# A change to a kernel

A Trainium2 kernel in raw Bass. Each change is traced through the code before it is run; then its result is given, and at the end why.

## The inputs

From the reference program:

~~~python
D_MODEL = 1024
BATCH = 1
SEQ = 256
DEPTH = 1
HEAD_DIM = 64
MOBA_HEADS = 8
MOBA_BLOCK = 256
MOBA_TOPK = 3
MOBA_Q_CHUNK = 16
SWA_Q_HEADS = 8
SWA_KV_HEADS = 2
SWA_WINDOW = 128
MEM_LEN = 256
XATTN_HEADS = 4
XATTN_HEAD_DIM = 128
N_GROUPS = 4
EXPERTS_PER_GROUP = 8
EXPERT_TOPK = 2
D_EXPERT = 256
RMS_EPS = 1e-6
NEG = -1e30
MOBA_WIDTH = MOBA_HEADS * HEAD_DIM
SWA_Q_WIDTH = SWA_Q_HEADS * HEAD_DIM
SWA_KV_WIDTH = SWA_KV_HEADS * HEAD_DIM
IN_SPLITS = (MOBA_WIDTH, MOBA_WIDTH, MOBA_WIDTH,
             SWA_Q_WIDTH, SWA_KV_WIDTH, SWA_KV_WIDTH,
             D_MODEL, D_MODEL)
IN_WIDTH = sum(IN_SPLITS)
kernel_name = "hybrid_moba_swa_gated_hiermoe"
_drawn_inputs = setup_inputs
def setup_inputs(seed: int = 0) -> dict:
    key = jax.random.key(seed)
    ks = jax.random.split(key, 24)
    L, D = DEPTH, D_MODEL
    f32 = jnp.float32
    nrm = lambda k, shape, fan_in: jax.random.normal(k, shape, f32) * (fan_in ** -0.5)
    gain = lambda k, shape: 1.0 + 0.02 * jax.random.normal(k, shape, f32)
    return {
        "x": jax.random.normal(ks[0], (BATCH, SEQ, D), f32),
        "mem": jax.random.normal(ks[1], (BATCH, MEM_LEN, D), f32),
        "mix_norm_g": gain(ks[2], (L, D)),
        "w_in": nrm(ks[3], (L, D, IN_WIDTH), D),
        "moba_out_w": nrm(ks[4], (L, MOBA_WIDTH, D), MOBA_WIDTH),
        "swa_out_w": nrm(ks[5], (L, SWA_Q_WIDTH, D), SWA_Q_WIDTH),
        "swa_sinks": 0.5 * jax.random.normal(ks[6], (L, SWA_Q_HEADS), f32),
        "mix_out_w": nrm(ks[7], (L, D, D), D),
        "xattn_norm_g": gain(ks[8], (L, D)),
        "mem_norm_g": gain(ks[9], (L, D)),
        "xattn_wq": nrm(ks[10], (L, D, XATTN_HEADS * XATTN_HEAD_DIM), D),
        "xattn_wkv": nrm(ks[11], (L, D, 2 * XATTN_HEADS * XATTN_HEAD_DIM), D),
        "xattn_wo": nrm(ks[12], (L, XATTN_HEADS * XATTN_HEAD_DIM, D), XATTN_HEADS * XATTN_HEAD_DIM),
        "ffn_norm_g": gain(ks[13], (L, D)),
        "router_group_w": nrm(ks[14], (L, D, N_GROUPS), D),
        "router_group_b": 0.01 * jax.random.normal(ks[15], (L, N_GROUPS), f32),
        "router_expert_w": nrm(ks[16], (L, D, N_GROUPS * EXPERTS_PER_GROUP), D),
        "router_expert_b": 0.01 * jax.random.normal(ks[17], (L, N_GROUPS * EXPERTS_PER_GROUP), f32),
        "expert_w_gate": nrm(ks[18], (L, N_GROUPS, EXPERTS_PER_GROUP, D, D_EXPERT), D),
        "expert_w_up": nrm(ks[19], (L, N_GROUPS, EXPERTS_PER_GROUP, D, D_EXPERT), D),
        "expert_w_down": nrm(ks[20], (L, N_GROUPS, EXPERTS_PER_GROUP, D_EXPERT, D), D_EXPERT),
        "final_norm_g": gain(ks[21], (D,)),
    }
def setup_inputs(seed=0):
    import zlib
    import numpy as np
    out = dict(_drawn_inputs(seed))
    spreads = {}
    factors = {'xattn_norm_g': 8.0,
     'mem_norm_g': 8.0,
     'router_group_b': 200.0,
     'router_expert_b': 42.488,
     'final_norm_g': 20.814,
     'ffn_norm_g': 8.0}
    for name, (base, spread) in spreads.items():
        noise = np.random.default_rng([zlib.crc32(name.encode()), seed]).standard_normal(out[name].shape)
        drawn = base * np.exp(spread * noise) if base else spread * noise
        out[name] = __import__('jax').numpy.asarray(drawn.astype(out[name].dtype))
    for name, factor in factors.items():
        out[name] = (out[name] * factor).astype(out[name].dtype)
    return out
~~~

## The kernel

This version passes the check below. Parts that the changes do not touch are left out, as marked.

~~~python
from contextlib import ExitStack
import concourse.bass as bass
from concourse import mybir
P = 128
def hybrid_layer(nc, x, mem, mix_norm_g, w_in, moba_out_w, swa_out_w, swa_sinks, mix_out_w, xattn_norm_g,
                 mem_norm_g, xattn_wq, xattn_wkv, xattn_wo, ffn_norm_g, router_group_w, router_group_b,
                 router_expert_w, router_expert_b, expert_w_gate, expert_w_up, expert_w_down,
                 final_norm_g, out):
    F32, F32R = mybir.dt.float32, mybir.dt.float32r
    I32, U32 = mybir.dt.int32, mybir.dt.uint32
    ALU, ACT, AX = mybir.AluOpType, mybir.ActivationFunctionType, mybir.AxisListType
    T, D = x.shape[1], x.shape[2]
    TT, KD = T // P, D // P
# ... lines 14 to 20 stand in the diff
    KF = FE // P
    WIN = 32
    QE = P // WIN
    QUADS = NE // QE
    ROUNDS = T // WIN
    EPS, NEG, BIG = 1e-6, -1e30, -3e38
    UNLISTED = 1000
    CW = 256
    HK = 4
    SK = T + WINDOW
    win = w_in[0].rearrange("(k p) n -> p k n", p=P)
    wkv = xattn_wkv[0].rearrange("(k p) n -> p k n", p=P)
    wq = xattn_wq[0].rearrange("(k p) n -> p k n", p=P)
    wmix = mix_out_w[0].rearrange("(k p) n -> p k n", p=P)
    wa = moba_out_w[0].rearrange("(k p) n -> p k n", p=P)
    wb = swa_out_w[0].rearrange("(k p) n -> p k n", p=P)
    wo = xattn_wo[0].rearrange("(k p) n -> p k n", p=P)
    def both_halves(w, col):
# ... lines 39 to 61 left out
    NW, NS = 3, 3
    GU_CHUNKS, MOE_CHUNKS = KD, KD + KF * 2
    BODY_QUADS = 4
    BODIES, BODY_CHUNKS = QUADS // BODY_QUADS, BODY_QUADS * MOE_CHUNKS
    SLOTS = 24
    LAST_QUAD = BODY_QUADS - 1
# ... lines 68 to 82 left out
    with ctx:
# ... lines 84 to 163 left out
        fin_rows = sb("fin_rows", [P, TT, D], F32, slot_at[0])
# ... lines 165 to 193 left out
        ident = sb("ident", [P, P], F32)
# ... lines 195 to 198 left out
        mean_sq = sb("mean_sq", [P, 4 + 1, TT, 2], F32)
        mean_eps, rnorm = (sb(n, [P, 4 + 1, TT], F32) for n in ("mean_eps", "rnorm"))
        mhalf = sb("mhalf", [P, TT], F32)
# ... lines 202 to 213 left out
        PJ, SC, PT, PO = ([ctx.enter_context(nc.psum_tensor(f"{n}{i}", [P, 512], F32)) for i in range(2)]
                          for n in ("proj", "score", "probt", "attno"))
        LOGIT, LISTED, COUNTS = SC[0], SC[1], PT[0]
        ACC = ((PO[0], PJ[1]), (PO[1], PT[1]))
        HID_T, SEL_T = PT[0][:, 0:KF * P], SC[1][:, 0:T]
        NT_BANKS = (PT[0], PT[1], SC[0], SC[1])
        NT_BANKS3 = (SC[0], SC[1], PT[1], PO[1])
        def sem(name):
            return ctx.enter_context(nc.semaphore(name))
        x_in = [sem(f"x_in{t}") for t in range(TT)]
# ... lines 224 to 226 left out
        w_in_sem = [sem(f"w_loaded{i}") for i in range(NW)]
# ... lines 228 to 235 left out
        sq_done, ms_done, rs_done, xn_done, row_ps, row_set = (
            sem(n) for n in ("sq_done", "ms_done", "rs_done", "xn_done", "row_ps", "row_set"))
# ... lines 238 to 240 left out
                             "mix_hi", "mix_lo"))
        sig_done, mg_part, mg_sum, mg_hi, mg_lo = (
            sem(n) for n in ("sig_done", "mg_part", "mg_sum", "mg_hi", "mg_lo"))
        xscale_set = sem("xscale_set")
        xs_ps, xs_max, xs_exp, xs_inv, xs_norm, xpt_ps, xpt_act, xpt_dve, xpv_ps, ox_hi, ox_lo = (
            sem(n) for n in ("xs_ps", "xs_max", "xs_exp", "xs_inv", "xs_norm", "xpt_ps", "xpt_act", "xpt_dve",
                             "xpv_ps", "ox_hi", "ox_lo"))
        h3_act, h3_dve, r_ew, r_weight, r_posm, r_slots, w_step, logits_ps = (
            sem(n) for n in ("h3_act", "h3_dve", "r_ew", "r_weight", "r_posm", "r_slots", "w_step", "logits_ps"))
        r_step, r_top, r_exp, r_mask, pos_ps, trips_set = (
            sem(n) for n in ("r_step", "r_top", "r_exp", "r_mask", "pos_ps", "trips_set"))
        sel_made, gather_ps, moe_x_sb, selT_ps, selT_sb, chunk_used, silu_done, hid_done = (
            sem(n) for n in ("sel_made", "gather_ps", "moe_x_sb", "selT_ps", "selT_sb", "chunk_used",
                             "silu_done", "hid_done"))
        hidT_ps, hidT_sb, y_act, y_dve, y0_ps = (
            sem(n) for n in ("hidT_ps", "hidT_sb", "y_act", "y_dve", "y0_ps"))
        slots_moved = sem("slots_moved")
        xg_done, res_copied = sem("xg_done"), sem("res_copied")
# ... lines 259 to 265 stand in the diff
        STEPS = HEADS + 3
        FIRST_UNDER = 6
        XS_BANKS = (SC[0], SC[1], PO[0], PO[1])
        UNITS = 2 * PAIRS
        def s_max_count(j):
            return 2 * min(j + 1, PAIRS) + 4 * max(j + 1 - PAIRS, 0)
        def s_exp_count(j):
            return 4 * min(j + 1, PAIRS) + 5 * max(j + 1 - PAIRS, 0)
        @block.sync
        def _(sp):
            def load_half(g):
                if g >= NW:
                    sp.wait_ge(lo_done, g - NW + 1)
                sp.dma_start(w_raw[:, g % NW], halves[g]).then_inc(w_in_sem[g % NW], 16)
            def load_whole(i, body):
                q, c = divmod(i, MOE_CHUNKS)
                s, e0 = slot_of_chunk(i), (body * BODY_QUADS + q) * QE
                if c < GU_CHUNKS:
# ... lines 284 to 287 left out
                sp.dma_start(slots[s][:].unsqueeze(1), src).then_inc(moe_in[s], 16)
            def load_half_rows(c, s, e0, arrived):
                kh, e = divmod(c, QE)
                dst = slots[s][:].rearrange("p (j n) -> p j n", j=2)
                sp.dma_start(dst[:, 0:1], wg_v[kh, :, e0 + e:e0 + e + 1, :]).then_inc(arrived, 16)
                sp.dma_start(dst[:, 1:2], wu_v[kh, :, e0 + e:e0 + e + 1, :]).then_inc(arrived, 16)
            def load_down_pair(c, s, e0, arrived):
                kt, pair = divmod(c - GU_CHUNKS, 2)
                dst = slots[s][:].rearrange("p (e d) -> p e d", e=2)
                for i in range(2):
                    e = e0 + 2 * pair + i
                    sp.dma_start(dst[:, i:i + 1], wd_v[kt, :, e:e + 1, :]).then_inc(arrived, 16)
            def load_first(i):
                if i >= MOE_CHUNKS:
                    load_whole(i, 0)
                elif i < GU_CHUNKS:
                    load_half_rows(i, i, 0, first_in[i])
                else:
                    load_down_pair(i, i, 0, first_in[i])
            def load_last(c):
                s, e0 = slot_of_chunk(LAST_QUAD * MOE_CHUNKS + c), NE - QE
                if c < GU_CHUNKS:
                    load_half_rows(c, s, e0, last_in[c])
                elif c < GU_CHUNKS + 2:
                    load_down_pair(c, s, e0, last_in[c])
                else:
                    half = c - GU_CHUNKS - 2
                    sp.dma_start(slots[s][:].rearrange("p (e d) -> p e d", e=QE),
                                 wd_v[1, :, e0:e0 + QE, half * 512:(half + 1) * 512]).then_inc(last_in[c], 16)
            for t in range(TT):
# ... lines 318 to 325 stand in the diff
            sp.dma_start(wr[:, :, NG:NG + NE], router_expert_w[0].rearrange("(k p) n -> p k n", p=P))\
                .then_inc(wr_in, 16)
            prefetched = 0
            for g in range(NW, NH):
                load_half(g)
                if g >= 12 and g % 3 == 0 and prefetched < 8:
                    load_first(prefetched)
                    prefetched += 1
                if g == 2 * at["merge"] + 2:
                    sp.wait_ge(pv_ps, UNITS)
                    load_first(8)
                if g in (2 * at["kx"] + 4, 2 * at["kx"] + 6):
                    sp.wait_ge(mg_lo, 4)
                    load_first(9 + (g - 2 * at["kx"] - 4) // 2)
                if g in (2 * V1 + 3, 2 * V1 + 4):
                    sp.wait_ge(half_done, 2 * last["qx"] + 2)
                    load_first(11 + g - 2 * V1 - 3)
            assert prefetched == 8
            sp.wait_ge(half_done, 2 * V1 + 2)
            load_first(13)
            load_first(14)
            sp.wait_ge(xpt_ps, XH)
            load_first(15)
            sp.wait_ge(lo_done, NH)
            load_first(16)
            load_first(17)
            for b in range(NS):
                sp.wait_ge(half_done, NH - NS + b + 1)
                load_first(18 + b)
            sp.wait_ge(logits_ps, 1)
            load_first(21)
            load_first(22)
            sp.wait_ge(xg_done, 2 * TT)
            sp.wait_ge(res_copied, 1)
            load_first(23)
            LAST = LAST_QUAD * MOE_CHUNKS
            for i in range(SLOTS, LAST):
                sp.wait_ge(chunk_used, user_before(i))
                load_whole(i, 0)
            sp.wait_ge(trips_set, 1)
            turns = sp.value_load(trips[0:1, 0:1], min_val=BODIES - 1, max_val=BODIES * ROUNDS - 1)
            with sp.Fori(0, turns) as turn:
                for i in range(LAST, LAST + BODY_CHUNKS):
                    sp.wait_ge(chunk_used, turn * BODY_CHUNKS + user_before(i))
                    load_whole(i % BODY_CHUNKS, (turn + i // BODY_CHUNKS) % BODIES)
            for c in range(MOE_CHUNKS):
                sp.wait_ge(chunk_used, turns * BODY_CHUNKS + user_before(LAST + c))
                load_last(c)
# ... lines 374 to 384 stand in the diff
            pool.memset(ident[:], 0.0).then_inc(c_misc, 1)
            pool.memset(mean_sq[:], 0.0)
            pool.memset(ones[:], 1.0).then_inc(c_ones, 1)
            pool.wait_ge(c_misc, 1)
            pool.affine_select(out=ident[:], in_=ident[:], compare_op=ALU.not_equal, fill=1.0, base=0,
                               pattern=[[-1, P]], channel_multiplier=1).then_inc(c_ident, 1)
            pool.memset(mhalf[:], -0.5).then_inc(c_misc, 1)
            for kind in range(2):
                pool.iota(dist[:, kind, 0:P], [[1, P]], base=0, channel_multiplier=-1,
                          allow_small_or_imprecise_dtypes=True).then_inc(c_misc, 1)
                pool.iota(dist[:, kind, P:SK], [[1, T]], base=-P, channel_multiplier=-1,
                          allow_small_or_imprecise_dtypes=True).then_inc(c_misc, 1)
            pool.wait_ge(c_misc, 6)
            for kind in range(2):
                pool.affine_select(out=dist[:, kind, 0:P], in_=dist[:, kind, 0:P], compare_op=ALU.is_ge,
                                   fill=NEG, base=0, pattern=[[-1, P]], channel_multiplier=1).then_inc(c_misc, 1)
                pool.affine_select(out=dist[:, kind, P:SK], in_=dist[:, kind, P:SK], compare_op=ALU.is_ge,
# ... lines 402 to 415 left out
            def inverse_root(n):
                for t in range(TT):
                    pool.wait_ge(ms_done, 2 * n + t + 1)
                    pool.tensor_tensor(rnorm[:, n, t:t + 1], mean_eps[:, n, t:t + 1], mhalf[:, 0:1], ALU.pow)\
                        .then_inc(rs_done, 1)
            inverse_root(0)
            pool.wait_ge(c_gain, 2)
            pool.wait_ge(wr_in, 32)
            pool.tensor_tensor(wrg[:], wr[:], gains[:, X3_NORM].unsqueeze(2).broadcast_to([P, KD, NG + NE]),
                               ALU.mult).then_inc(c_misc, 1)
            inverse_root(MEM_NORM)
            for j in range(UNITS):
                pool.wait_ge(s_inv, j + 1)
                for tt in range(TT):
                    cols = slice(0, P) if tt == 0 else slice(P, SK)
                    for hh in range(2):
                        i = 2 * tt + hh
                        pool.tensor_scalar(scores[:, j % 2, hh, cols], scores[:, j % 2, hh, cols],
                                           rinv[:, j % 2, i:i + 1], 1.0, ALU.mult, ALU.mult).then_inc(s_norm, 1)
            inverse_root(X2_NORM)
            for h in range(XH):
                pool.wait_ge(xs_inv, h + 1)
                for tt in range(TT):
                    pool.tensor_scalar(xprob[:, h, tt], xprob[:, h, tt], xinv[:, h, tt:tt + 1], 1.0,
                                       ALU.mult, ALU.mult).then_inc(xs_norm, 1)
            inverse_root(X3_NORM)
            written = 0
            def then(op):
                nonlocal written
                op.then_inc(w_step, 1)
                written += 1
                pool.wait_ge(w_step, written)
            pool.wait_ge(r_ew, 1)
            for t in range(TT):
                pool.tensor_scalar(wfirst[:, t], iota_e[:], e_idf[:, t, 0:1], ew[:, 0, t:t + 1], ALU.is_equal,
                                   ALU.mult).then_inc(w_step, 1)
                written += 1
# ... lines 453 to 459 stand in the diff
            for i, g in enumerate((mem_norm_g, xattn_norm_g, ffn_norm_g)):
                act.dma_start(g_rows[i * KD:(i + 1) * KD, :], g[0].rearrange("(k p) -> k p", p=P)).then_inc(gain_in, 16)
            act.wait_ge(c_misc, 2)
            act.wait_ge(c_ones, 1)
            act.activation(xscale[:, 0:1], mhalf[:, 0:1], ACT.Square)
            act.dma_start(sink_row[:], swa_sinks).then_inc(small_in, 16)
            act.dma_start(br[:, 0:NG], router_group_b).then_inc(small_in, 16)
            act.dma_start(br[:, NG:NG + NE], router_expert_b).then_inc(small_in, 16)
            def squares(n, src, t, half, junk=xn):
                cols = slice(half * 512, (half + 1) * 512)
                act.activation(junk[:, t, cols], src, ACT.Square, scale=float(D) ** -0.5,
                               accum_out=mean_sq[:, n, t, half:half + 1]).then_inc(sq_done, 1)
            def whole_squares(n, rows, t):
                act.activation(xn[:, t], rows[:, t], ACT.Square, scale=float(D) ** -0.5,
                               accum_out=mean_sq[:, n, t, 0:1]).then_inc(sq_done, 1)
            def row_squares(n, rows, t, half):
                act.activation(PO[0][:], rows[:, t, half * 512:(half + 1) * 512], ACT.Square, scale=float(D) ** -0.5,
                               accum_out=mean_sq[:, n, t, half:half + 1]).then_inc(sq_done, 1)
                act.wait_ge(sq_done, 5 + 4 * (n - X2_NORM) + 2 * half + t)
            def unit_hi(n, hi, u):
                act.wait_ge(nt_ps, 4 * n + u + 1)
                for i in range(2):
                    k = 2 * u + i
                    op = act.activation(hi[:, k], NT_BANKS[u][:, i * T:(i + 1) * T], ACT.Copy,
                                        scale=gains[:, n, k:k + 1])
                op.then_inc(nt_hi, 1)
            def split_hi(g):
                if g >= NH:
                    return
                act.wait_ge(w_in_sem[g % NW], 16 * (g // NW + 1))
# ... lines 490 to 492 left out
            def evacuate(c):
                k, i, src = kinds[c], kinds[:c].count(kinds[c]), PJ[c % 2]
                two = src[:].rearrange("p (a n) -> p a n", a=2)
                act.wait_ge(half_done, 2 * c + 2)
                if k == "va":
                    for t in range(TT):
                        act.wait_ge(rs_done, t + 1)
                        op = act.activation(va[:, t, i * CW:(i + 1) * CW], src[:, t * CW:(t + 1) * CW], ACT.Copy,
                                            scale=rnorm[:, 0, t:t + 1])
# ... lines 502 to 508 left out
            def exponentials(j):
                b = j % 2
                act.wait_ge(s_max, s_max_count(j))
                for tt in range(TT):
                    cols = slice(0, P) if tt == 0 else slice(P, SK)
                    for hh in range(2):
                        i = 2 * tt + hh
                        act.activation(scores[:, b, hh, cols], scores[:, b, hh, cols], ACT.Exp,
# ... lines 517 to 519 left out
            def prob_out(j):
# ... lines 521 to 523 left out
                for hh in range(2):
                    act.activation(probT[:, hh], PT[hh][:, 0:SK], ACT.Copy).then_inc(pt_sb, 1)
# ... lines 526 to 528 left out
            act.wait_ge(x_in[0], 16)
# ... lines 530 to 535 left out
            act.wait_ge(w_in_sem[0], 16)
            act.activation(w_hi[0][:, 2:4], w_raw[:, 0, 2:4], ACT.Copy).then_inc(hi_done, 1)
            act.wait_ge(w_in_sem[1], 16)
# ... lines 539 to 542 left out
            act.wait_ge(x_in[1], 16)
            whole_squares(0, xres, 1)
            for c in range(FIRST_UNDER):
# ... lines 546 to 549 left out
                if c == 0:
                    act.wait_ge(mem_in, 16)
                    act.wait_ge(sq_done, TT)
                    for t in range(TT):
                        whole_squares(MEM_NORM, mem_raw, t)
# ... lines 555 to 569 left out
            for u in range(4):
                unit_hi(MEM_NORM, memT_hi, u)
# ... lines 572 to 594 left out
            for m in range(4):
                step(at["mix"] + m)
                if m:
                    unit_hi(X2_NORM, h2T_hi, m - 1)
            step(last["kx"])
            unit_hi(X2_NORM, h2T_hi, 3)
# ... lines 601 to 603 left out
            for half in range(2):
                for t in range(TT):
                    row_squares(X2_NORM, xres, t, half)
# ... lines 607 to 609 left out
            def xexponentials(h):
                act.wait_ge(xs_max, 2 * h + 2)
                for tt in range(TT):
                    act.activation(xprob[:, h, tt], XS_BANKS[h][:, tt * T:(tt + 1) * T], ACT.Exp,
                                   scale=xscale[:, tt:tt + 1], bias=xnmax[:, h, tt:tt + 1],
# ... lines 615 to 625 left out
            for h in range(XH):
                if h % 2 == 0:
# ... lines 628 to 630 left out
                    act.activation(xpT[:, 0], PT[0][:], ACT.Copy).then_inc(xpt_act, 1)
# ... lines 632 to 636 left out
            def h3_out(u):
                act.wait_ge(nt_ps, 4 * X3_NORM + u + 1)
# ... lines 639 to 642 left out
            for t in range(TT):
                row_squares(X3_NORM, xres, t, 0)
            h3_out(2)
            act.wait_ge(ev_dve, evac_count(NC - 1))
            for t in range(TT):
                row_squares(X3_NORM, xres, t, 1)
            for t in range(TT):
                act.wait_ge(rs_done, 2 * X3_NORM + t + 1)
                for h in range(2):
                    runs = slice(h * RUN, (h + 1) * RUN)
                    src = xres[:, t].rearrange("p (q r) -> p r q", r=KD)[:, runs]
                    dst = xg[:, t].rearrange("p (r q) -> p r q", r=KD)[:, runs]
                    act.activation(dst, src, ACT.Copy, scale=rnorm[:, X3_NORM, t:t + 1]).then_inc(xg_done, 1)
# ... lines 656 to 659 left out
            for t in range(TT):
                act.activation(e2[:, t:t + 1], e_top[:, t, 1:2], ACT.Exp, bias=e_neg[:, t:t + 1]).then_inc(r_exp, 1)
            def expert_quad(n):
                act.wait_ge(chunk_used, n * MOE_CHUNKS + GU_CHUNKS)
                act.activation(hid[:], PJ[0][:, 0:FE], ACT.Silu).then_inc(silu_done, 1)
                act.wait_ge(hidT_ps, n + 1)
                act.activation(hidT[:], HID_T.rearrange("p (k s) -> p k s", k=KF), ACT.Copy).then_inc(hidT_sb, 1)
                act.wait_ge(y0_ps, n + 1)
                act.activation(y0_sb[:], SC[0][:], ACT.Copy).then_inc(y_act, 1)
            for q in range(LAST_QUAD):
                expert_quad(q)
            act.wait_ge(trips_set, 1)
            turns = act.value_load(trips[0:1, 0:1], min_val=BODIES - 1, max_val=BODIES * ROUNDS - 1)
            with act.Fori(0, turns) as turn:
                for q in range(LAST_QUAD, LAST_QUAD + BODY_QUADS):
                    expert_quad(turn * BODY_QUADS + q)
            expert_quad(turns * BODY_QUADS + LAST_QUAD)
# ... lines 677 to 688 stand in the diff
                dve.wait_ge(sq_done, sq_count(n, t))
                dve.tensor_scalar(mean_eps[:, n, t:t + 1], mean_sq[:, n, t, 0:1], mean_sq[:, n, t, 1:2], EPS,
                                  ALU.add, ALU.add).then_inc(ms_done, 1)
            def normalise(n, src, tiles=range(TT)):
                for t in range(TT):
                    means(n, t)
                for t in tiles:
                    dve.wait_ge(rs_done, 2 * n + t + 1)
                    dve.tensor_scalar(xn[:, t], src[:, t], rnorm[:, n, t:t + 1], None, ALU.mult).then_inc(xn_done, 1)
            def unit_lo(n, hi, lo, u):
                dve.wait_ge(nt_hi, 4 * n + u + 1)
                for i in range(2):
                    k = 2 * u + i
                    op = dve.scalar_tensor_tensor(out=lo[:, k], in0=NT_BANKS[u][:, i * T:(i + 1) * T],
                                                  scalar=gains[:, n, k:k + 1], in1=hi[:, k].bitcast(F32),
                                                  op0=ALU.mult, op1=ALU.subtract)
                op.then_inc(nt_lo, 1)
# ... lines 706 to 711 left out
            def bias_and_max(j):
# ... lines 713 to 716 left out
                for hh in range(2):
                    h = 2 * (j % PAIRS) + hh
                    dve.scalar_tensor_tensor(out=scores[:, b, hh], in0=dist[:, int(swa)], scalar=2.0 ** -(h + 1),
                                             in1=SC[hh][:, 0:SK], op0=ALU.mult, op1=ALU.add).then_inc(s_bias, 1)
                dve.wait_ge(s_bias, 2 * j + 2)
                for tt in range(TT):
                    cols = slice(0, P) if tt == 0 else slice(P, SK)
                    dve.tensor_reduce(nmax[:, b, tt], scores[:, b, :, cols], axis=AX.X, op=ALU.max,
                                      negate=True).then_inc(s_max, 1)
                if swa:
# ... lines 727 to 732 left out
                    dve.tensor_tensor(sink_arg[:, b].rearrange("p (t h) -> p t h", t=2), nmax[:, b],
                                      sinks[:, h:h + 2].unsqueeze(1).broadcast_to([P, 2, 2]), ALU.add)\
                        .then_inc(s_max, 1)
            sunk = [0]
            def inverse_sums(j):
                b = j % 2
                dve.wait_ge(s_exp, s_exp_count(j))
                if j >= PAIRS:
                    dve.tensor_tensor(rsum[:, b], rsum[:, b], sink_exp[:, b], ALU.add).then_inc(c_sink, 1)
# ... lines 742 to 748 left out
            def evacuate(c):
                k, i, src = kinds[c], kinds[:c].count(kinds[c]), PJ[c % 2]
# ... lines 751 to 758 left out
                elif k == "kvb":
# ... lines 760 to 763 left out
                    for t in range(TT):
                        op = dve.tensor_scalar(vb[:, t], src[:, T + t * P:T + (t + 1) * P], rnorm[:, 0, t:t + 1], None,
# ... lines 766 to 771 left out
            def part_lo(g, part):
                cols = slice(2 * part, 2 * part + 2)
                dve.wait_ge((hi_part, hi_done)[part], g + 1)
                dve.tensor_tensor(w_lo[g][:, cols], w_raw[:, g, cols], w_hi[g][:, cols].bitcast(F32), ALU.subtract)\
# ... lines 776 to 785 left out
            for t in range(TT):
                means(0, t)
            for c in range(FIRST_UNDER):
# ... lines 789 to 803 left out
                if c == 1:
                    normalise(MEM_NORM, mem_raw)
# ... lines 806 to 819 left out
            for u in range(4):
                unit_lo(MEM_NORM, memT_hi, memT_lo, u)
# ... lines 822 to 825 left out
            for m in range(4):
# ... lines 827 to 831 left out
                dve.tensor_tensor(ga, ga, PJ[c % 2][:].rearrange("p (a n) -> p a n", a=2), ALU.mult)\
# ... lines 833 to 837 left out
                dve.tensor_tensor(gb, gb, PT[c % 2][:].rearrange("p (a n) -> p a n", a=2), ALU.mult)\
# ... lines 839 to 841 left out
                dve.tensor_tensor(ga, ga, gb, ALU.add).then_inc(mg_sum, 1)
            def add_residual(src, col):
                dst = xres[:, :, col:col + CW]
                dve.tensor_tensor(dst, dst, src[:].rearrange("p (t n) -> p t n", t=TT), ALU.add).then_inc(ev_dve, 1)
# ... lines 846 to 851 left out
            for c in range(at["mix"], last["mix"] + 1):
                step(c)
                dve.wait_ge(half_done, 2 * c + 2)
                add_residual(PJ[c % 2], (c - at["mix"]) * CW)
                if c > at["mix"]:
                    unit_lo(X2_NORM, h2T_hi, h2T_lo, c - at["mix"] - 1)
            step(last["kx"])
            unit_lo(X2_NORM, h2T_hi, h2T_lo, 3)
            step(at["vx"])
            for t in range(TT):
                means(X2_NORM, t)
            step(at["qx"])
            dve.wait_ge(rs_done, 2 * (X2_NORM + 1))
            dve.tensor_scalar(xscale[:], rnorm[:, X2_NORM], XSCALE, None, ALU.mult).then_inc(xscale_set, 1)
# ... lines 866 to 891 left out
            for h in range(XH):
                if h % 2:
# ... lines 894 to 896 left out
                    dve.tensor_copy(xpT[:, 1], PT[1][:]).then_inc(xpt_dve, 1)
# ... lines 898 to 903 left out
            def h3_out(u):
                dve.wait_ge(nt_ps, 4 * X3_NORM + u + 1)
                dve.tensor_copy(h3T[u][:], NT_BANKS3[u][:].rearrange("p (k q) -> p k q", k=2))\
                    .then_inc(h3_dve, 1)
            for m in range(4):
                c, half = at["xo"] + m // 2, m % 2
                dve.wait_ge(half_done, 2 * c + half + 1)
                add_residual((PT if half else PJ)[c % 2], m * CW)
# ... lines 912 to 914 left out
            for t in range(TT):
                means(X3_NORM, t)
# ... lines 917 to 927 left out
            dve.wait_ge(rs_done, 2 * (X3_NORM + 1))
            dve.wait_ge(logits_ps, 1)
            for t in range(TT):
                mark([t], dve.scalar_tensor_tensor(out=g_log[:, t, 0:NG], in0=LOGIT[:, t * 64:t * 64 + NG],
                                                   scalar=rnorm[:, X3_NORM, t:t + 1], in1=br_all[:, 0:NG],
                                                   op0=ALU.mult, op1=ALU.add))
# ... lines 934 to 936 left out
            for t in range(TT):
                dve.scalar_tensor_tensor(out=logit[:, t], in0=LOGIT[:, t * 64 + NG:t * 64 + NG + NE],
                                         scalar=rnorm[:, X3_NORM, t:t + 1], in1=br_all[:, NG:NG + NE],
                                         op0=ALU.mult, op1=ALU.add)
# ... lines 941 to 949 left out
            mark(both_tiles, dve.scalar_tensor_tensor(out=e_log[:],
                                                      in0=other[:].unsqueeze(3).broadcast_to([P, TT, NG, EPG]),
                                                      scalar=BIG, in1=logit[:].rearrange("p t (g e) -> p t g e", g=NG),
                                                      op0=ALU.mult, op1=ALU.add))
# ... lines 954 to 966 left out
            dve.tensor_tensor(both[:], picked[:, :, 0], picked[:, :, 1], ALU.add).then_inc(r_mask, 1)
# ... lines 968 to 971 left out
            dve.scalar_tensor_tensor(out=posm[:], in0=LISTED[:, 0:TT * NE].rearrange("p (t e) -> p t e", t=TT),
                                     scalar=float(UNLISTED), in1=both[:].bitcast(F32), op0=ALU.add, op1=ALU.mult)\
# ... lines 974 to 979 left out
            one_hots(slice(0, QE))
# ... lines 981 to 986 left out
            mark(both_tiles, dve.tensor_reduce(nover[:], over[:, 0:ROUNDS - 1], axis=AX.X, op=ALU.add))
            after(both_tiles)
            dve.tensor_scalar(trips[:], nover[:], float(BODIES), float(BODIES - 1), ALU.mult, ALU.add).then_inc(trips_set, 1)
            dve.wait_ge(r_exp, 2 * TT)
            mark(both_tiles, dve.scalar_tensor_tensor(out=den[:], in0=e2[:], scalar=1.0, in1=g_sum[:], op0=ALU.add,
# ... lines 992 to 998 left out
            def expert_quad(n, experts, next_experts=None):
                for u in range(4):
                    pair = slice(u % 2 * 2, u % 2 * 2 + 2)
# ... lines 1002 to 1009 left out
                dve.tensor_scalar(posm[:, :, experts], posm[:, :, experts], -float(WIN), None, ALU.add)\
# ... lines 1011 to 1013 left out
                dve.tensor_tensor(hid[:], hid[:], PJ[0][:, FE:2 * FE], ALU.mult).then_inc(hid_done, 1)
# ... lines 1015 to 1018 left out
                dve.wait_ge(chunk_used, n * MOE_CHUNKS + MOE_CHUNKS)
                dve.tensor_copy(y1_sb[:], SC[1][:]).then_inc(y_dve, 1)
            def experts_of(q, body=0):
                return bass.ds(body * (BODY_QUADS * QE) + q * QE, QE)
            for q in range(LAST_QUAD):
                expert_quad(q, experts_of(q), experts_of(q + 1))
            dve.wait_ge(trips_set, 1)
            turns = dve.value_load(trips[0:1, 0:1], min_val=BODIES - 1, max_val=BODIES * ROUNDS - 1)
            with dve.Fori(0, turns) as turn:
                body, next_body = turn % BODIES, (turn + 1) % BODIES
                expert_quad(turn * BODY_QUADS + LAST_QUAD, experts_of(LAST_QUAD, body), experts_of(0, next_body))
                for q in range(LAST_QUAD):
                    expert_quad(turn * BODY_QUADS + (BODY_QUADS + q), experts_of(q, next_body),
                                experts_of(q + 1, next_body))
            expert_quad(turns * BODY_QUADS + LAST_QUAD, experts_of(LAST_QUAD, BODIES - 1))
            dve.wait_ge(fin_in, 16)
            for t in range(TT):
                dve.wait_ge(sq_done, sq_count(X3_NORM, TT - 1) + t + 1)
# ... lines 1037 to 1046 stand in the diff
            def transpose_unit(banks, src, u, t):
                for i in range(2):
                    k = 2 * u + i
                    op = pe.transpose(banks[u][:, i * T + t * P:i * T + (t + 1) * P], src[:, t, k * P:(k + 1) * P],
                                      ident[:])
                return op
            def transpose_normalised(ready):
                for units in ((0, 1), (2, 3)):
                    for t in range(TT):
                        pe.wait_ge(*ready[t])
                        for u in units:
                            op = transpose_unit(NT_BANKS, xn, u, t)
                            if t == TT - 1:
                                op.then_inc(nt_ps, 1)
            def transpose_residual(banks, u, added_count):
                pe.wait_ge(ev_dve, added_count)
                for t in range(TT):
                    op = transpose_unit(banks, xres, u, t)
# ... lines 1065 to 1069 left out
            def half_chunk(g, hi, lo, ready=None, before=0, tiles=1):
# ... lines 1071 to 1073 left out
                ps = PT[c % 2] if own and h else PJ[c % 2]
                if h == 0 and c >= 2:
                    pe.wait_ge(ev_dve if kinds[c - 2] in ON_DVE else ev_act, evac_count(c - 2))
                if g == 2 * at["merge"] + 1:
                    pe.wait_ge(nt_lo, 4 * MEM_NORM + 2)
# ... lines 1079 to 1101 left out
            def pair_scores(j):
# ... lines 1103 to 1107 left out
                for tt in range(TT):
                    for hh in range(2):
                        rows = slice(hh * HD, (hh + 1) * HD)
# ... lines 1111 to 1116 left out
            def pair_transposes(j):
# ... lines 1118 to 1120 left out
                for hh in range(2):
                    for i in range(3):
                        cols = slice(i * P, (i + 1) * P)
                        op = pe.transpose(PT[hh][:, cols], scores[:, j % 2, hh, cols], ident[:])
                op.then_inc(pt_ps, 1)
            def pair_values(j):
                swa, i = divmod(j, PAIRS)
                if swa:
                    pe.wait_ge(ev_dve, evac_count(at["kvb"]))
                else:
                    pe.wait_ge(ev_act, evac_count(at["va"] + i // 2))
                pe.wait_ge(pt_sb, 2 * j + 2)
                if j >= 2:
                    pe.wait_ge(mix_lo, j - 1)
                for tt, kt, cols in ((0, 0, slice(0, P)), (1, 0, slice(P, 2 * P)), (1, 1, slice(2 * P, SK))):
                    for hh in range(2):
                        h = 2 * i + hh
                        v = vb[:, kt, (h // 4) * HD:(h // 4 + 1) * HD] if swa else va[:, kt, h * HD:(h + 1) * HD]
                        op = pe.matmul(PO[j % 2][hh * HD:(hh + 1) * HD, tt * P:(tt + 1) * P], v, probT[:, hh, cols],
# ... lines 1140 to 1149 stand in the diff
                pe.wait_ge(x_in[t], 16)
                for u in range(4):
# ... lines 1152 to 1158 stand in the diff
                else:
                    half_chunk(g, hT_hi, hT_lo)
                if g == 2:
                    consts = PO[0][:, P:]
                    pe.wait_ge(c_gain, 1)
                    pe.wait_ge(gain_in, 48)
                    pe.transpose(consts[:, 0:3 * KD], g_rows[:], ident[0:3 * KD, 0:3 * KD])
                    consts = consts[:, 3 * KD:]
                    pe.wait_ge(c_ones, 1)
                    pe.wait_ge(small_in, 48)
                    pe.matmul(consts[:, 0:HEADS], ones[0:1, :], sink_row[:], start=True, stop=True)
                    pe.matmul(consts[:, HEADS:HEADS + NG + NE], ones[0:1, :], br[:], start=True, stop=True)
                    pe.wait_ge(rs_done, TT)
                    for t in range(TT):
                        op = pe.matmul(PO[1][:, T + t * P:T + (t + 1) * P],
                                       rnorm[:, 0, t:t + 1].broadcast_to([P, P]), ident[:], start=True, stop=True)
                    op.then_inc(row_ps, 1)
# ... lines 1176 to 1202 left out
            chunk(at["qx"], h2T_hi, h2T_lo, nt_lo, 4 * X2_NORM, 2)
# ... lines 1204 to 1216 left out
            def x_transposes(h):
                pe.wait_ge(xs_norm, 2 * h + 2)
                for mt in range(2):
                    for tt in range(TT):
                        op = pe.transpose(PT[h % 2][:, mt * T + tt * P:mt * T + (tt + 1) * P],
                                          xprob[:, h, tt, mt * P:(mt + 1) * P], ident[:])
# ... lines 1223 to 1261 left out
            def copy_residual(half):
                for t in range(TT):
                    op = pe.matmul(ACC[t][half][:], ident[:], xres[:, t, half * 512:(half + 1) * 512], start=True,
                                   stop=True)
                return op
            pe.wait_ge(sq_done, sq_count(X3_NORM, TT - 1))
# ... lines 1268 to 1272 left out
            pe.matmul(LISTED[:, 0:2 * NE], below_r[:], flat, start=True, stop=False, skip_group_check=True)
            pe.matmul(LISTED[:, NE:2 * NE], ones_r[:], both[:, 0], start=False, stop=True, skip_group_check=True)\
                .then_inc(pos_ps, 1)
            pe.matmul(COUNTS[:, 0:NE], ones_r[:], both[:, 0], start=True, stop=False)
            pe.matmul(COUNTS[:, 0:NE], ones_r[:], both[:, 1], start=False, stop=True).then_inc(pos_ps, 1)
            def gather(half):
                for k in range(half * 4, half * 4 + 4):
                    for t in range(TT):
                        op = pe.matmul(SC[k // 2 % 2][:, (k % 2) * P:(k % 2 + 1) * P], xg[:, t, k * P:(k + 1) * P],
                                       sel[:, t].rearrange("p e s -> p (e s)"), start=t == 0, stop=t == TT - 1)
                    if k % 2 == 1:
                        op.then_inc(gather_ps, 1)
            pe.wait_ge(xg_done, 2 * TT)
            pe.wait_ge(sel_made, 1)
            gather(0)
            def gate_up_by_halves(q, n, arrived):
                for k in range(KD):
                    kh, r = divmod(k, RUN)
# ... lines 1291 to 1296 stand in the diff
                        pe.wait_ge(moe_x_sb, n * 4 + k // 2 + 1)
                    for e in range(QE):
                        s = slot_of_chunk(q * MOE_CHUNKS + kh * QE + e)
                        both_w = slots[s][:].rearrange("p (j r f) -> p r j f", j=2, r=RUN)[:, r]
                        op = pe.matmul(PJ[0][e * WIN:(e + 1) * WIN, :].rearrange("p (j f) -> p j f", j=2),
                                       moe_x[:, k % 4, e * WIN:(e + 1) * WIN], both_w,
                                       start=k == 0, stop=k == KD - 1)
                        if r == RUN - 1:
                            op.then_inc(chunk_used, 1)
            def gate_up_whole(q, n, body):
                for c in range(GU_CHUNKS):
                    i = q * MOE_CHUNKS + c
                    pe.wait_ge(moe_in[slot_of_chunk(i)], landed(i, body))
                for k in range(KD):
                    if k == KD // 2:
                        gather(1)
                    if k % 2 == 0:
                        pe.wait_ge(moe_x_sb, n * 4 + k // 2 + 1)
                    for e in range(QE):
                        pair = slot_pairs[slot_of_chunk(q * MOE_CHUNKS + 2 * e) // 2]
                        op = pe.matmul(PJ[0][e * WIN:(e + 1) * WIN, :].rearrange("p (j f) -> p j f", j=2),
# ... lines 1318 to 1322 left out
            def transposes(n, hid_columns):
                pe.wait_ge(sel_made, n * 2 + 2)
                for t in range(TT):
                    op = pe.transpose(SEL_T[:, t * P:(t + 1) * P], sel[:, t].rearrange("p e s -> p (e s)"), ident[:])
                op.then_inc(selT_ps, 1)
                pe.wait_ge(hid_done, n + 1)
                for k in range(KF):
                    op = pe.transpose(HID_T[:, k * P:(k + 1) * P], hid_columns[:, k], ident[:])
# ... lines 1331 to 1352 left out
            def down_columns(half):
                s = slot_of_chunk(LAST_QUAD * MOE_CHUNKS + GU_CHUNKS + 2 + half)
# ... lines 1355 to 1359 left out
            def back_to_tokens(t, half):
                pe.matmul(ACC[t][half][:], selwT[:, t * P:(t + 1) * P], (y0_sb, y1_sb)[half][:], start=False,
# ... lines 1362 to 1398 left out
            def last_quad(n):
                gate_up_by_halves(LAST_QUAD, n, last_in)
# ... lines 1401 to 1404 left out
                down_pairs(LAST_QUAD, 0, 0)
                pe.wait_ge(selT_sb, n + 1)
                down_pairs(LAST_QUAD, 1, 0)
# ... lines 1408 to 1418 left out
            for q in range(1, LAST_QUAD):
# ... lines 1420 to 1422 left out
            with pe.Fori(0, turns) as turn:
                whole_quad(LAST_QUAD, turn * BODY_QUADS + LAST_QUAD, turn)
                for q in range(LAST_QUAD):
                    whole_quad(q, turn * BODY_QUADS + (BODY_QUADS + q), turn + 1)
            last_quad(turns * BODY_QUADS + LAST_QUAD)
# ... lines 1428 to 1449 left out
~~~

## The check

Each version is built for the chip and then run in the instruction-level simulator with its race detector on. The run must end, and the outputs must be finite and agree with the reference within bounds. A version can fail by a data race, a semaphore race, a deadlock, NaN or inf, wrong values, a read of memory that it has not written, or a refusal by the build. The simulator fills memory that was never written with NaN and refuses most reads of bytes that still belong to an earlier tile.

## Change 1, to the kernel above

~~~diff
--- before.py
+++ after.py
@@ -14,7 +14,7 @@
     HD, HEADS, WINDOW = 64, 8, 128
     PAIRS = HEADS // 2
     XH = 4
-    WARM = (6, 0, 4)
+    WARM = (5, 0, 5)
     XSCALE = float(P) ** -0.5
     NG, EPG = expert_w_gate.shape[1], expert_w_gate.shape[2]
     NE, FE = NG * EPG, expert_w_gate.shape[4]
@@ -259,7 +259,7 @@
         back_ps = [[sem(f"back_ps{t}{half}") for half in range(2)] for t in range(TT)]
         fin_xg, fin_act, fin_dve, out_done = (sem(n) for n in ("fin_xg", "fin_act", "fin_dve", "out_done"))
         block = ctx.enter_context(nc.Block())
-        MEM_NORM, X2_NORM, X3_NORM = 1, 2, 3
+        MEM_NORM, X2_NORM, X3_NORM, FINAL_NORM = 1, 2, 3, 4
         V1 = last["vx"]
         def sq_count(n, t):
             return 2 * n + t + 1 if n in (0, MEM_NORM) else 4 + 4 * (n - X2_NORM) + 3 + t
@@ -318,8 +318,10 @@
                 sp.dma_start(xres[:, t], x[0, t * P:(t + 1) * P, :]).then_inc(x_in[t], 16)
             sp.dma_start(w_raw[:, 0, 0:2], halves[0][:, 0:2]).then_inc(w_first_in, 16)
             sp.dma_start(w_raw[:, 0, 2:4], halves[0][:, 2:4]).then_inc(w_in_sem[0], 16)
+            sp.wait_ge(x_in[1], 16)
             for g in range(1, NW):
                 load_half(g)
+            sp.wait_ge(w_in_sem[0], 16)
             sp.dma_start(gains_moe[:], ffn_norm_g[0].rearrange("(p h r) -> p h r", p=P, r=RUN)).then_inc(gm_in, 16)
             sp.dma_start(mem_raw[:], mem[0].rearrange("(t p) d -> p t d", p=P)).then_inc(mem_in, 16)
             sp.dma_start(wr[:, :, 0:NG], router_group_w[0].rearrange("(k p) n -> p k n", p=P)).then_inc(wr_in, 16)
@@ -374,11 +376,10 @@
             sp.wait_ge(chunk_used, turns * BODY_CHUNKS + LAST)
             sp.dma_start(fin_g[:], final_norm_g.rearrange("(a n) -> a n", a=1).broadcast_to([P, D]))\
                 .then_inc(fin_in, 16)
-            for t in range(TT):
-                for half, scaled in ((1, fin_dve), (0, fin_act)):
-                    cols = slice(half * 512, (half + 1) * 512)
-                    sp.wait_ge(scaled, t + 1)
-                    sp.dma_start(out[0, t * P:(t + 1) * P, cols], fin_rows[:, t, cols]).then_inc(out_done, 16)
+            for t, half in ((0, 1), (0, 0), (1, 1)):
+                cols = slice(half * 512, (half + 1) * 512)
+                sp.wait_ge(fin_dve if half else fin_act, t + 1)
+                sp.dma_start(out[0, t * P:(t + 1) * P, cols], fin_rows[:, t, cols]).then_inc(out_done, 16)
             sp.wait_ge(out_done, 16 * 2 * TT)
         @block.gpsimd
         def _(pool):
@@ -453,7 +454,17 @@
                 then(pool.tensor_scalar(wboth[:, t], iota_e[:], e_idf[:, t, 1:2], ew[:, 1, t:t + 1], ALU.is_equal,
                                         ALU.mult))
                 pool.tensor_tensor(wboth[:, t], wboth[:, t], wfirst[:, t], ALU.add).then_inc(r_weight, 1)
-            inverse_root(4)
+            squares_before = sq_count(X3_NORM, TT - 1)
+            for t in range(TT):
+                pool.wait_ge(sq_done, squares_before + t + 1)
+                pool.tensor_scalar(mean_eps[:, FINAL_NORM, t:t + 1], mean_sq[:, FINAL_NORM, t, 0:1], EPS, None, ALU.add)\
+                    .then_inc(ms_done, 1)
+            for t in range(TT):
+                pool.wait_ge(ms_done, 2 * FINAL_NORM + t + 1)
+                pool.wait_ge(sq_done, squares_before + TT + t + 1)
+                pool.scalar_tensor_tensor(out=rnorm[:, FINAL_NORM, t:t + 1], in0=mean_sq[:, FINAL_NORM, t, 1:2],
+                                          scalar=mean_eps[:, FINAL_NORM, t:t + 1], in1=mhalf[:, 0:1], op0=ALU.add,
+                                          op1=ALU.pow).then_inc(rs_done, 1)
         @block.scalar
         def _(act):
             act.dma_start(g_first[:], mix_norm_g[0].rearrange("(k p) -> k p", p=P)).then_inc(first_gain_in, 16)
@@ -677,12 +688,14 @@
             for half in range(2):
                 for t in range(TT):
                     act.wait_ge(back_ps[t][half], turns * BODY_QUADS + BODY_QUADS)
-                    squares(4, ACC[t][half][:], t, half, fin_rows)
+                    squares(FINAL_NORM, ACC[t][half][:], t, half, fin_rows)
             for t in range(TT):
                 act.wait_ge(fin_xg, t + 1)
-                act.wait_ge(rs_done, 2 * 4 + t + 1)
+                act.wait_ge(rs_done, 2 * FINAL_NORM + t + 1)
                 act.activation(fin_rows[:, t, 0:512], fin_half[:, t], ACT.Copy,
-                               scale=rnorm[:, 4, t:t + 1]).then_inc(fin_act, 1)
+                               scale=rnorm[:, FINAL_NORM, t:t + 1]).then_inc(fin_act, 1)
+            act.wait_ge(fin_act, TT)
+            act.dma_start(out[0, P:T, 0:512], fin_rows[:, 1, 0:512]).then_inc(out_done, 16)
         @block.vector
         def _(dve):
             def means(n, t):
@@ -1037,10 +1050,8 @@
                 dve.tensor_tensor(fin_half[:, t], ACC[t][0][:],
                                   fin_g[:, 0:512], ALU.mult).then_inc(fin_xg, 1)
             for t in range(TT):
-                means(4, t)
-            for t in range(TT):
-                dve.wait_ge(rs_done, 2 * 4 + t + 1)
-                dve.scalar_tensor_tensor(out=fin_rows[:, t, 512:], in0=ACC[t][1][:], scalar=rnorm[:, 4, t:t + 1],
+                dve.wait_ge(rs_done, 2 * FINAL_NORM + t + 1)
+                dve.scalar_tensor_tensor(out=fin_rows[:, t, 512:], in0=ACC[t][1][:], scalar=rnorm[:, FINAL_NORM, t:t + 1],
                                          in1=fin_g[:, 512:], op0=ALU.mult, op1=ALU.mult).then_inc(fin_dve, 1)
         @block.tensor
         def _(pe):
@@ -1140,10 +1151,10 @@
                                        start=kt == 0, stop=kt == tt)
                 op.then_inc(pv_ps, 1)
             pe.wait_ge(c_ident, 1)
-            def warm(times):
+            def warm(bank, times):
                 for _ in range(times):
-                    pe.matmul(PJ[1][:, 0:P], ident[:], ident[:], start=True, stop=True)
-            warm(WARM[0])
+                    pe.matmul(bank[:, 0:P], ident[:], ident[:], start=True, stop=True)
+            warm(PJ[1], WARM[0])
             pe.wait_ge(first_gain_in, 16)
             pe.transpose(PO[0][:, 0:KD], g_first[:], ident[0:KD, 0:KD]).then_inc(c_gain_ps, 1)
             for t in range(TT):
@@ -1152,7 +1163,7 @@
                     op = transpose_unit(NT_BANKS, xres, u, t)
                     if t == TT - 1:
                         op.then_inc(nt_ps, 1)
-                warm(WARM[1 + t])
+                warm(PJ[1], WARM[1 + t])
             for g in range(2 * FIRST_UNDER):
                 if g < 2:
                     half_chunk(g, hT_hi, hT_lo, nt_lo, 0, 2)
@@ -1291,6 +1302,8 @@
                     if r == 0:
                         if kh == 1:
                             gather(1)
+                            if q == LAST_QUAD:
+                                warm(PT[0], 10)
                         for e in range(QE):
                             pe.wait_ge(arrived[kh * QE + e], 32)
                     if k % 2 == 0:
~~~

### Trace

1. The hunks in order.
   - `WARM` goes from (6,0,4) to (5,0,5).
   - The name `FINAL_NORM = 4` is added.
   - SP gains waits on `x_in[1]` and `w_in_sem[0]`.
   - SP stores three output quarters instead of four.
   - Pool replaces `inverse_root(4)` with its own additions and a fused power (`sq_done`, `ms_done`, `rs_done`, `mean_eps`, `rnorm`).
   - ACT renames the index and issues the fourth store (`out_done`).
   - DVE loses `means(4, t)`.
   - `warm` takes a bank, and both old calls pass `PJ[1]`.
   - Ten warm matmuls go into `PT[0]` inside `gate_up_by_halves` for `q == LAST_QUAD`.

2. `WARM`. PE now runs 5 matmuls, then 0 after t=0 and 5 after t=1, all into `PJ[1][:, 0:P]`. They read `ident`, which is behind `pe.wait_ge(c_ident, 1)`. Could a warm result leak into chunk 1, the first user of `PJ[1]`? The old code already put 4 warm matmuls at that point, before g=0. Matmuls complete in program order on TensorE, so the extra one also lands before chunk 1 starts. Nobody reads the bank in between, since evacuation of chunk 1 waits `half_done` 4.

3. New SP waits. Can `sp.wait_ge(x_in[1], 16)` hang? The loop above it issues the `xres[:, t]` load with `then_inc(x_in[t], 16)` for t=0 and t=1, with nothing before it from another engine. It is met. `sp.wait_ge(w_in_sem[0], 16)` follows the `w_raw[:, 0, 2:4]` load, which adds 16. `load_half(1)` and `load_half(2)` use semaphores 1 and 2, and the next adder to `w_in_sem[0]` is `load_half(3)`, issued later on the same queue. So only one DMA can supply the 16. The delayed gains, memory and router loads keep their own semaphores, and their consumers simply wait longer.

4. Square counts. `sq_count(X3_NORM, 1)` = 4 + 4 + 3 + 1 = 12, so `squares_before` is 12. ACT's last loop has half outside and t inside:
   - count 13 is half 0, t 0
   - count 14 is half 0, t 1
   - count 15 is half 1, t 0
   - count 16 is half 1, t 1

   Pool waits 13 before reading `mean_sq[:, 4, 0, 0:1]` and 14 before `mean_sq[:, 4, 1, 0:1]`. Then it waits 12 + 2 + 0 + 1 = 15 and 16 before the `1:2` columns. Each read matches its writer. All `sq_done` increments in the printed lines come from ACT, whose queue is strict FIFO.

5. `ms_done` now has two incrementing engines. Could a DVE increment stand in for a Pool one? DVE makes 2 each for norms 0 to 3, so 8. Pool has already waited for 8 in `inverse_root(X3_NORM)` (2·3+1+1 = 8), before its own increments 9 and 10. `pool.wait_ge(ms_done, 9)` can be met only by the t=0 addition and 10 only by t=1. The removed DVE `means(4, t)` would have been counts 9 and 10, and those are gone, so the totals agree.

6. Arithmetic. First comes `mean_eps` = half-0 mean + EPS. Then (half-1 mean + `mean_eps`) is raised to `mhalf` = -0.5, with `op0=ALU.add` and `op1=ALU.pow`. That is the old value, up to rounding. The `mhalf` memset precedes `pool.wait_ge(c_misc, 6)`, and earlier roots use it. Operands are [P,1] fp32 in SBUF, so the rule that GpSimd cannot touch PSUM is respected.

7. Is `pool.scalar_tensor_tensor` with `pow` legal on this engine? Pool already runs `tensor_tensor` with `ALU.pow`, and `tensor_scalar` with a [P,1] pointer plus a second op. The Trainium skill does not say that this two-tensor form is refused there or that it is allowed. No printed line shows it on Pool, so this stays a residual risk.

8. `rs_done`. Pool has made 8, then makes 9 and 10. ACT waits 2·4+t+1 = 9 and 10, and DVE the same. With `means` gone, DVE lost its direct waits on 15 and 16. Before DVE overwrites `fin_rows[:, t, 512:]`, where ACT's squares put junk, count 9 requires `sq_done` 15 and count 10 requires 16. The same chain keeps ACT's read of `ACC[t][1]` apart from DVE's read of that bank. While DVE reads `ACC[0][1]` = `PJ[1]`, ACT may read `ACC[1][1]` = `PT[1]`, a different bank. The collision suspicion ends there.

9. `fin_half`. DVE reads `ACC[t][0]` after count 13+t, which is unchanged, and ACT waits `fin_xg` t+1. ACT's rewrite of `fin_rows[:, t, 0:512]` follows its own square junk through `rs_done`.

10. Stores. SP does (0,1) after `fin_dve` 1, (0,0) after `fin_act` 1 and (1,1) after `fin_dve` 2. ACT does `out[0, 128:256, 0:512]` from `fin_rows[:, 1, 0:512]` after `act.wait_ge(fin_act, TT)`, which is 2. That count fires on completion of the second scale. The four quarters cover 256 × 1024 exactly once. The shared `out_done` receives 3·16 from SP and 16 from ACT, and the single wait is for 16·2·2 = 64, so it needs every increment. A partial mixture cannot satisfy it.

11. `warm(PT[0], 10)`. With `RUN` = 4, it fires at k=4, once, in the last quad with count n. `PT[0]` is `COUNTS` and `HID_T` (columns 0 to 255). The writes hit columns 0 to 127. Could ACT still be copying `HID_T` of quad n-1 into `hidT`? PE's down matmuls of n-1 consume `hidT`, and the `y0_ps` and `chunk_used` counts rest on them; their exact wait lines are left out. They cannot be right without the `hidT_sb` wait, and they belong to a quad that precedes `last_quad` in PE order. `COUNTS` readers precede `trips_set`, which bounds the loop already run. The next `HID_T` transposes need `hid_done` n+1, which comes after this gate-up, so they overwrite the warm output.

12. Accumulation bits. `start=True` clears the bits of bank `PT[0]` only. The open groups are in `PJ[0]` (gate-up) and in `ACC` = `PO[0]`, `PJ[1]`, `PO[1]`, `PT[1]`. `PJ[1]` would have been damaged, but the new call names `PT[0]`, so no partial sum loses its bits. First-quad calls with q=0 skip the warm.

13. Weighing. No certain fault appears. The riskiest new access is the ten writes into `PT[0]`, closed by PE's dependence on `hidT` from the previous quad and by `hid_done` for the next transposes. The left-out `hidT_sb` wait and Pool's fused power are the remaining doubts. The forecast is that the version builds, ends and agrees with the reference.

Verdict before the run: it passes the check (chance of passing: 85 in 100).

### Result

The version was refused by the build.

~~~text
ValueError: I-905: Engine Pool is invalid for TensorScalarPtr instruction. Must be DVE. A scalar_tensor_tensor runs only on the Vector engine (DVE), and the compiler refuses the program. Use nc.vector.scalar_tensor_tensor
  line 1459, in kernel: hybrid_layer(nc, *args)
  line 384, in hybrid_layer: @block.gpsimd
  line 465, in _: pool.scalar_tensor_tensor(out=rnorm[:, FINAL_NORM, t:t + 1], in0=mean_sq[:, FINAL_NORM, t, 1:2],
~~~

## Trying a fix

Step 7 names it: `pool.scalar_tensor_tensor(out=rnorm[:, FINAL_NORM, t:t + 1], ...)` becomes the TensorScalarPtr instruction I-905, which the build refuses on Pool. Two `tensor_tensor` operations, add then `ALU.pow`, keep the work there; `then` orders them. The other printed `scalar_tensor_tensor` calls are on DVE.

~~~diff
--- before.py
+++ after.py
@@ -463,7 +463,8 @@
                 pool.wait_ge(ms_done, 2 * FINAL_NORM + t + 1)
                 pool.wait_ge(sq_done, squares_before + TT + t + 1)
-                pool.scalar_tensor_tensor(out=rnorm[:, FINAL_NORM, t:t + 1], in0=mean_sq[:, FINAL_NORM, t, 1:2],
-                                          scalar=mean_eps[:, FINAL_NORM, t:t + 1], in1=mhalf[:, 0:1], op0=ALU.add,
-                                          op1=ALU.pow).then_inc(rs_done, 1)
+                then(pool.tensor_tensor(mean_eps[:, FINAL_NORM, t:t + 1], mean_eps[:, FINAL_NORM, t:t + 1],
+                                        mean_sq[:, FINAL_NORM, t, 1:2], ALU.add))
+                pool.tensor_tensor(rnorm[:, FINAL_NORM, t:t + 1], mean_eps[:, FINAL_NORM, t:t + 1], mhalf[:, 0:1],
+                                   ALU.pow).then_inc(rs_done, 1)
         @block.scalar
         def _(act):
~~~

Pool already builds `tensor_tensor` with both `ALU.add` and `ALU.pow`, so the refusal should go. The helper advances `written` with each `w_step` increment, and its wait puts the sum before the power. `ms_done` and `rs_done` keep totals of 10. The build stopped before any simulation, so a fault in the `PT[0]` warm matmuls or the split stores could still appear; the printed waits make that unlikely. Chance of passing: 88 in 100.

The patched version passed the check.

The run confirms that the refusal is gone and that the whole patched version agrees with the reference; it was not run on a chip. The patch cures the fault for the check. It keeps both final additions and the power on Pool, and gives up only the fused form: each tile takes one more instruction and a `w_step` wait. The warm matmuls and the split stores were not tested alone. For `warm(PT[0], 10)` the printed waits are not enough: PE's wait on `hidT_sb`, which step 11 relies on, is in left-out lines.

## Why change 1 failed

The rule comes from the message: a `scalar_tensor_tensor` is accepted only on the Vector engine. It is decided by instruction and engine, so fp32 [P, 1] operands in SBUF and waits in the right order do not help. Before the change these lines were protected because `inverse_root(4)` left Pool only a `tensor_tensor` with `ALU.pow`, the form used for norms 0 to 3, while DVE made the additions in `means(4, t)`.

On a chip. The build refuses this version, so no program exists and nothing reaches a chip.

The trace in hindsight. Step 7 reached the right line and asked the right question: "Is `pool.scalar_tensor_tensor` with `pow` legal on this engine?" It then left it as "a residual risk", and step 13 ranked it below the `PT[0]` writes. Step 13's "No certain fault appears" and its forecast that the version builds were false. Pool's `tensor_tensor` with `pow` and its `tensor_scalar` with a [P, 1] pointer are different calls, and neither vouches for the combined form.

The printed code gave a strong hint. Every other printed `scalar_tensor_tensor` is issued from `dve`, among them those in `unit_lo`, `bias_and_max`, the router logits, `posm`, `den` and the last output scale. In the printed lines Pool computes with `tensor_tensor`, `tensor_scalar`, `memset`, `iota` and `affine_select`. A compute call new to its engine was the first risk to weigh.

The counts in steps 4, 5, 8 and 10 stand on recount. The patched version keeps the `warm(PT[0], 10)` call, the split stores and the new SP waits, and it passes the check.

To carry over. When work moves from the Vector engine to Pool, check each instruction kind for legality there by its own name; that Pool accepts `tensor_tensor` and `tensor_scalar` with the same ALU operation does not cover `scalar_tensor_tensor`, which the build accepts only on the Vector engine.
